# A change to a kernel

A Trainium2 kernel in raw Bass. Each change is traced through the code before it is run; then its result is given, and at the end why.

## The inputs

From the reference program:

~~~python
D_MODEL = 1024
BATCH = 1
SEQ = 1024
DEPTH = 1
HEAD_DIM = 64
BLK = 128
CONV_CH = D_MODEL // 4
CONV_K = 31
SWA_HEADS = 4
SWA_KV_HEADS = 2
SWA_WINDOW = 128
RET_HEADS = 4
RET_QK = 64
RET_V = 128
NSA_HEADS = 4
NSA_CMP_LEN = 32
NSA_CMP_STRIDE = 16
NSA_CMP_HIDDEN = 256
NSA_SLC_LEN = 64
NSA_TOPN = 8
NSA_WINDOW = 512
NSA_FORCE = 1e4
N_EXPERTS = 64
TOP_K = 6
N_GROUPS = 8
TOPK_GROUPS = 4
D_EXPERT = D_MODEL // 4
ROUTE_SCALE = 2.5
MOE_BLK = 128
N_BRANCH = 4
ALPHA = (2 * DEPTH) ** 0.25
BETA = (8 * DEPTH) ** -0.25
LN_EPS = 1e-5
NEG_INF = -1e30
IN_WIDTHS = (
    2 * CONV_CH,
    SWA_HEADS * HEAD_DIM, SWA_KV_HEADS * HEAD_DIM, SWA_KV_HEADS * HEAD_DIM,
    RET_HEADS * RET_QK, RET_HEADS * RET_QK, RET_HEADS * RET_V, RET_HEADS * RET_V,
    NSA_HEADS * HEAD_DIM,
    HEAD_DIM, HEAD_DIM, HEAD_DIM, HEAD_DIM, HEAD_DIM, HEAD_DIM,
    3 * NSA_HEADS,
    N_BRANCH * D_MODEL,
)
kernel_name = 'hybrid_conv_swa_retention_nsa_moe_deepnorm'
~~~

The reference program's inputs, by name, type and shape:

~~~text
x: float32 [1, 1024, 1024]
w_in: float32 [1, 1024, 7308]
conv_dw: float32 [1, 31, 256]
conv_db: float32 [1, 256]
conv_ln_g: float32 [1, 256]
conv_ln_b: float32 [1, 256]
swa_sink: float32 [1, 4]
ret_gn_g: float32 [1, 512]
ret_gn_b: float32 [1, 512]
nsa_pe_k: float32 [1, 32, 64]
nsa_w1_k: float32 [1, 2048, 256]
nsa_w2_k: float32 [1, 256, 64]
nsa_pe_v: float32 [1, 32, 64]
nsa_w1_v: float32 [1, 2048, 256]
nsa_w2_v: float32 [1, 256, 64]
p_conv: float32 [1, 256, 1024]
p_swa: float32 [1, 256, 1024]
p_ret: float32 [1, 512, 1024]
p_nsa: float32 [1, 256, 1024]
w_out: float32 [1, 1024, 1024]
ln1_g: float32 [1, 1024]
ln1_b: float32 [1, 1024]
router_w: float32 [1, 64, 1024]
router_b: float32 [1, 64]
moe_wg: float32 [1, 64, 1024, 256]
moe_wu: float32 [1, 64, 1024, 256]
moe_wd: float32 [1, 64, 256, 1024]
sh_wg: float32 [1, 1024, 256]
sh_wu: float32 [1, 1024, 256]
sh_wd: float32 [1, 256, 1024]
ln2_g: float32 [1, 1024]
ln2_b: float32 [1, 1024]
~~~

## The kernel

This version passes the check below. Parts that the changes do not touch are left out, as marked.

~~~python
from contextlib import ExitStack
import numpy as np
import concourse.bass as bass
from concourse import mybir
F32, F32R, I32, BF16 = mybir.dt.float32, mybir.dt.float32r, mybir.dt.int32, mybir.dt.bfloat16
ALU, ACT, AX = mybir.AluOpType, mybir.ActivationFunctionType, mybir.AxisListType
P = 128
D = 1024
S = 1024
KD = D // P
NT = S // P
HALF = 512
CONV_K, CONV_C = 31, 2
DH = 64
NCMP, CMP_LEN, CMP_STRIDE, CMP_HID = 63, 32, 16, 256
NSLC, SLC = 16, 64
E, NG, TOPG, TOPK, FE = 64, 8, 4, 6, 256
EG = E // NG
ALPHA = float(2 ** 0.25)
EPS = 1e-5
ROUTE = 2.5
BIG = 1e33
NEG = -1e30
SLOPES = [2.0 ** -(i + 1) for i in range(8)]
# ... lines 25 to 30 stand in the diff
            'sh_wg', 'sh_wu', 'sh_wd', 'ln2_g', 'ln2_b']
O_CONV, O_SQ, O_SK, O_SV, O_RQ, O_RK, O_RV, O_RG, O_NQ = 0, 512, 768, 896, 1024, 1280, 1536, 2048, 2560
O_KC, O_KS, O_VS, O_KW, O_VW, O_GT, O_MG = 2816, 2944, 3008, 3072, 3136, 3200, 3212
def constants():
    q = np.arange(P)[:, None].astype(np.float64)
    out = {}
    out['ident'] = np.eye(P)
    j = np.arange(1024)[None, :]
    d = q + 896 - j
    out['dist_sel'] = np.where(d >= 0, d, BIG)
    j = np.arange(640)[None, :]
    d = q + 512 - j
# ... lines 43 to 87 left out
def chunk_list():
# ... lines 89 to 96 left out
    gates = [('merge', (j, b), one(O_MG + b * D + j * P)) for j in range(KD) for b in range(4)]
# ... lines 98 to 249 left out
        self.eng, self.sem, self.n = eng, sem, 0
# ... lines 251 to 254 left out
def front(nc, d, c_ap, c_at, yt, gates, y_done, half_merged, wo_in, piece_in, sem, keep):
    with ExitStack() as ctx:
        work_at = (nc.sbuf_base + 31) // 32 * 32
        def sb(name, shape, dt=F32):
            return ctx.enter_context(nc.sbuf_tensor(name, shape, dt))
# ... lines 260 to 288 left out
        eps = sb('eps', [P, 1])
        bank = [ctx.enter_context(nc.psum_tensor(f'a_bank{i}', [P, HALF], F32)) for i in range(8)]
# ... lines 291 to 298 left out
        x_nat = view(reg_a, 0, NT, D)
# ... lines 300 to 386 left out
        def raw_total(c):
            return sum(16 * len(CHUNKS[k][2]) for k in range(c % 2, c + 1, 2))
# ... lines 389 to 756 left out
        def _(act):
            order = Order(act, act_order)
            def half(c, h):
                kind, i, _ = CHUNKS[c]
                act.wait_ge(half_done, 2 * c + h + 1)
                if kind == 'merge':
# ... lines 763 to 765 left out
                    order.after(act.activation(gate_out[:, m % 2, :], bank[h][:, :], ACT.Tanh, scale=0.5))
# ... lines 767 to 779 left out
                if kind == 'kskw':
                    cols = slice(h * HALF, (h + 1) * HALF)
                    act.activation(k_slc[0:64, cols], bank[h][0:64, :], ACT.Copy)
                    act.activation(k_win[64:128, cols], bank[h][64:128, :], ACT.Copy).then_inc(half_out, 1)
                    return
                f, kw = (ACT.Tanh, dict(scale=0.5)) if kind in ('conv_gate', 'gate') else (ACT.Copy, {})
                act.activation(home(c, h), bank[h][:, :], f, **kw).then_inc(half_out, 1)
            for item in SCHEDULE:
                what = item[0]
                if item == ('xt', 4):
                    act.wait_ge(w_first_in, 16 * len(CHUNKS[0][2]))
                    act.activation(w_hi[:, 0, 0:4, :], w_raw[:, 0, 0:4, :], ACT.Copy).then_inc(w_first_hi, 1)
                if item == ('xt', 8):
                    act.wait_ge(w_in_s[0], raw_total(0))
                    act.activation(w_hi[:, 0, 4:8, :], w_raw[:, 0, 4:8, :], ACT.Copy).then_inc(w_hi_ready, 1)
                if item == ('mm', 2):
                    act.wait_ge(w_in_s[1], raw_total(1))
                    act.activation(w_hi[:, 1, :, :], w_raw[:, 1, :, :], ACT.Copy).then_inc(w_hi_ready, 1)
# ... lines 798 to 802 left out
                elif what == 'xt':
# ... lines 804 to 806 left out
                    act.activation(x_hi[:, k, h * HALF:(h + 1) * HALF], bank[2 + g % 4][:, :], ACT.Copy
                                   ).then_inc(x_hi_ready, 1)
                elif what == 'conv_var':
                    act.wait_ge(eps_ready, 1)
                    act.wait_ge(conv_var_done, 1)
                    for h in range(2):
                        ins = act.activation(conv_r[:, h * HALF:(h + 1) * HALF], bank[4 + h][:, :], ACT.Sqrt,
                                             bias=eps[:, 0:1])
# ... lines 815 to 818 left out
                elif what == 'ret_a':
# ... lines 820 to 825 left out
                    act.activation(v_n[:, s, :, :], T[:, 0:2 * P], ACT.Copy)
                    act.activation(RET[pair]['g'][:, :, n * P:(n + 1) * P],
                                   T[:, 2 * P:4 * P].rearrange('p (e c) -> p e c', e=2), ACT.Copy).then_inc(ret_v_out, 1)
                elif what == 'ret_norm':
                    pair = item[1]
                    act.wait_ge(ret_v_out, NT * (pair + 1))
                    act.activation(RET[pair]['th'], RET[pair]['g'], ACT.Tanh, scale=0.5).then_inc(ret_th, 1)
                    act.wait_ge(ret_mv, pair + 1)
                    act.activation(o_rstd[:, :], o_mv[:, :, 1], ACT.Sqrt, bias=eps[:, 0:1]).then_inc(ret_sd, 1)
                elif what == 'fill':
# ... lines 836 to 843 left out
                    elif kind == 'gate':
                        act.activation(gate_n[:, :, :], B[:, 0:96].rearrange('p (n g) -> p n g', n=NT), ACT.Copy, scale=0.5,
                                       bias=0.5).then_inc(fill_out, 1)
# ... lines 847 to 858 left out
                    act.activation(out, src, ACT.Copy).then_inc(fill_out, 1)
                elif what == 'out':
# ... lines 861 to 866 left out
                    act.activation(out_t[:, n % 2], bank[7][:, 256 * (n % 2):256 * (n % 2) + 256], ACT.Copy
                                   ).then_inc(tile_out, 1)
                elif what == 'exp':
# ... lines 870 to 875 left out
                    if pr['kind'] == 'swa':
                        act.activation(e_sink[:, s:s + 1], sink8[:, h:h + 1], ACT.Exp, scale=0.125,
                                       bias=m_neg[:, s:s + 1])
                    act.activation(soft[s][:, 0:L], soft[s][:, 0:L], ACT.Exp, scale=0.125, bias=m_neg[:, s:s + 1],
                                   accum_out=den[:, s:s + 1]).then_inc(exp_done, 1)
# ... lines 881 to 885 left out
                elif what == 'hidden_t':
                    act.wait_ge(hid_t_done, 1)
                    act.activation(hid[:, :, 0:NCMP],
                                   bank[2][:, 0:256].rearrange('p (j c) -> p j c', j=4)[:, :, 0:NCMP], ACT.Copy
                                   ).then_inc(hid_out, 1)
                elif what == 'compress':
                    act.wait_ge(cmp_done, 1)
                    act.activation(k_cmp[:, 0:NCMP], bank[3][:, 0:NCMP], ACT.Copy)
                    act.activation(v_cmp[0:NCMP, :], bank[4][0:NCMP, 0:DH], ACT.Copy).then_inc(cmp_out, 1)
                elif what == 'cmp_score':
                    n = item[1]
                    act.wait_ge(cmax_done, n + 1)
                    act.activation(cs[:, n % 2, :, :], cs[:, n % 2, :, :], ACT.Exp, scale=0.125).then_inc(cexp_done, 1)
            for i in range(2):
                act.wait_ge(gate_stored[i], 16 * len(gate_index))
            def p_high(j):
# ... lines 902 to 904 left out
                act.activation(p_hi[j % 2][:, :, :], p_raw[j % 2][:, :, :], ACT.Copy).then_inc(p_hi_ready, 1)
            for i, (a, b, cols) in enumerate(PIECES):
# ... lines 907 to 911 left out
                act.activation(y_hi[i // 4][:, a:b, :], y_raw(a, b, cols), ACT.Copy).then_inc(y_hi_ready, 1)
# ... lines 913 to 915 left out
        def _(dve):
            order = Order(dve, dve_order)
            dve.memset(eps[:, :], EPS).then_inc(eps_ready, 1)
            dve.memset(state[:, :, :], 0.0).then_inc(state_zero, 1)
            order.after(dve.memset(conv_h[:, :, 0:CONV_K - 1], 0.0))
            for item in SCHEDULE:
# ... lines 922 to 995 left out
                elif what == 'ret_b':
# ... lines 997 to 1009 left out
                    for e in range(2):
                        dve.bn_stats(o_stats[:, e * NT + n, :], O[:, e * P:(e + 1) * P])
                    dve.tensor_copy(R['v'][:, :, n * P:(n + 1) * P],
                                    O[:, 0:2 * P].rearrange('p (e c) -> p e c', e=2)).then_inc(ret_state, 1)
                elif what == 'ret_norm':
# ... lines 1015 to 1017 left out
                    for j in range(16):
                        ins = dve.bn_aggr(o_mv[:, j, :], o_stats[:, j, :])
# ... lines 1020 to 1163 left out
def back(nc, d, c_at, merged, w_out, work, rings_at, half_merged, wo_in, piece_in, consts_moe, x1d, acc, acc_odd, x1, out, sem):
    with ExitStack() as ctx:
        def sb(name, shape, dt=F32):
            return ctx.enter_context(nc.sbuf_tensor(name, shape, dt))
        x1_n = x1[:, 0:NT * D].rearrange('p (n d) -> p n d', d=D)
        x1_t = x1[:, NT * D + NU * D:2 * NT * D].rearrange('p (t k c) -> p t k c', t=NU, c=P)
        spare = x1[:, 2 * NT * D:2 * NT * D + 2048]
# ... lines 1171 to 1176 left out
        x1_late = sb('x1_late', [P, NT - NU, KD, P])
        assert nc.sbuf_base == late_at + 4 * (NT - NU) * D
        turned_x1 = lambda t: x1_t[:, t, :, :] if t < NU else x1_late[:, t - NU, :, :]
        bank = [ctx.enter_context(nc.psum_tensor(f'e_bank{i}', [P, HALF], F32)) for i in range(8)]
        s_gu = sh[:, 0:4096].rearrange('p (k f) -> p k f', k=KD)
# ... lines 1182 to 1187 left out
        norm1 = sb('norm1', [P, 2 * D])
        g1, b1 = norm1[:, 0:D], norm1[:, D:2 * D]
# ... lines 1190 to 1192 left out
        r_nat, r_t = x1_n[0:E, NT - 1, :], sb('r_t', [P, KD, E])
        eps = sb('b_eps', [P, 1])
        stats, mv, sd = sb('ln_stats', [P, 2, 2, 6]), sb('ln_mv', [P, 2, 2]), sb('ln_sd', [P, 2])
        w_gu = nc.alloc_sbuf_tensor_at('w_gu', [P, 4, 2, KD, FE], F32, offset=rings_at)
        w_d = nc.alloc_sbuf_tensor_at('w_d', [P, 4, 2, D], F32, offset=rings_at + 4 * 2 * KD * S)
# ... lines 1198 to 1200 left out
        tail_gu = w_gu[:, 0, :, :, :].rearrange('p m k f -> p (m k f)').rearrange('p (k f) -> p k f', k=KD)
        tail_d = w_gu[:, 1, 0, :, :].rearrange('p k f -> p (k f)').rearrange('p (k n) -> p k n', k=2)
        d_hi, d_lo, h_hi, h_lo = (nc.alloc_sbuf_tensor_at(name, [P, 2, n], F32R, offset=sh_at + at) for name, n, at in (
            ('d_hi', D, 0), ('d_lo', D, 8 * D), ('h_hi', P, 16 * D), ('h_lo', P, 16 * D + 8 * P)))
        d_hi, d_lo, h_hi, h_lo = d_hi[:, :, :], d_lo[:, :, :], h_hi[:, :, :], h_lo[:, :, :]
        work_at, spare_at = rings_at - 4 * KD * S, rings_at + 4 * (KD * S + 2 * NT * D)
        u_hi = nc.alloc_sbuf_tensor_at('u_hi', [P, 2, 2, 2, FE], F32R, offset=work_at + 4 * 6 * D)
        x_hi = nc.alloc_sbuf_tensor_at('x_g_hi', [P, 2, KD, P], F32R, offset=work_at + 4 * 2 * D)
        x_lo = nc.alloc_sbuf_tensor_at('x_g_lo', [P, 4, P], F32R, offset=sh_at + 16 * D + 16 * P)
        u_lo = [nc.alloc_sbuf_tensor_at(f'u_lo{j}', [P, 2, 2, FE], F32R, offset=at) for j, at in enumerate(
            (sh_at + 20 * D, spare_at))]
        x_gt = work[:, 2048:4096].rearrange('p (s k c) -> p s k c', s=2, c=P)
        wo_hi = nc.alloc_sbuf_tensor_at('wo_hi', [P, 4, D], F32R, offset=rings_at + 4 * 2 * KD * S)
# ... lines 1214 to 1219 stand in the diff
        assert nc.sbuf_base == zero_at + 4 * D
        zero = nc.alloc_sbuf_tensor_at('zero', [P, D], F32, offset=zero_at)[:, :]
        mask, run, pos = (spare[:, 512 * i:512 * (i + 1)].rearrange('p (n e) -> p n e', n=NT) for i in range(3))
        small = lambda at, width: spare[:, 1536 + at:1536 + at + width]
        biased, t8, cand, cut, gate_w = small(0, E), small(64, E), small(128, E + 2), small(194, E + 2), small(260, E)
        gs, cut_g, top_g, top, g_sum = small(324, 12), small(336, 12), small(348, 8), small(356, 8), small(364, 1)
        steps = work[:, 0:512].rearrange('p (e s) -> p e s', s=8)
        info = sb('info', [P, NT, E, 6], BF16)
        table, ends = sb('table', [1, 2 * MAXB + 1], I32), sb('ends', [1, E], I32)
        words = sb('words', [1, MAXB - 4], I32)
        table_f, words_f = work[0:1, 3072:3072 + 2 * MAXB], work[0:1, 3072 + 2 * MAXB:3072 + 3 * MAXB - 4]
        found, idx_f = sb('found', [P, 2, 6]), sb('idx_f', [P, 1])
        row_gate = sb('row_gate', [P, 4])
        idx_kept, idx, idx_out = sb('idx_kept', [P, 2], I32), sb('idx', [P, 2], I32), sb('idx_out', [P, 2], I32)
# ... lines 1234 to 1239 stand in the diff
        r_tr, r_ready, c_order, eps_set = sem('r_tr'), sem('r_ready'), sem('c_order'), sem('b_eps_set')
        mix_done, xa_ready, mv_done, sd_done, pre_read, x1_done = (sem('mix_done'), sem('xa_ready'), sem('mv_done'),
                                                                   sem('sd_done'), sem('pre_read'), sem('x1_done'))
        x1_tr, x1_t_out, router_done, x1_stored = sem('x1_tr'), sem('x1_t_out'), sem('router_done'), sem('x1_stored')
        scored, tail_in = sem('scored'), sem('tail_in')
        wo_hi_ready, wo_lo_ready, m_hi_ready, m_lo_ready = (
            sem(n) for n in ('wo_hi_ready', 'wo_lo_ready', 'm_hi_ready', 'm_lo_ready'))
        d_hi_ready, d_lo_ready, h_hi_ready = sem('d_hi_ready'), sem('d_lo_ready'), sem('h_hi_ready')
        zero_set, zero_in = sem('zero_set'), sem('zero_in')
        scattered = [sem('scattered0'), sem('scattered1')]
        odd_in = [sem(f'odd_in{t}') for t in range(NT)]
# ... lines 1251 to 1255 left out
        s_silu, s_h, s_ht, s_ht_out, s_down, s_y, s_acc_ready = (
            sem(n) for n in ('s_silu', 's_h', 's_ht', 's_ht_out', 's_down', 's_y', 's_acc_ready'))
        acc_in = [sem('acc_in0'), sem('acc_in1')]
        x_scaled, acc_rest, last_done = sem('x_scaled'), sem('acc_rest'), sem('last_done')
# ... lines 1260 to 1262 left out
        oh_ready, idx_done, idx_ready, xt_done, xgt_ready, sg_ready, h_ready, ht_done, ht_ready, \
            y_act, gathers, so_ready = (
                sem(n) for n in ('oh_ready', 'idx_done', 'idx_ready', 'xt_done', 'xgt_ready', 'sg_ready',
                                 'h_ready', 'ht_done', 'ht_ready', 'y_act', 'gathers', 'so_ready'))
        scale_done, normed, gained = sem('scale_done'), sem('normed'), sem('gained')
        ln_in2, mv_done2, sd_done2, row_done, out_stored, f_order = (
            sem(n) for n in ('ln_in2', 'mv_done2', 'sd_done2', 'row_done', 'out_stored', 'f_order'))
        block = ctx.enter_context(nc.Block())
        CREDIT = ((gu_blocks, 2), (d_blocks, 2), (h_ready, 2), (ht_done, 2), (y_act, 1), (xt_done, 1),
# ... lines 1272 to 1279 left out
        def up_weights(slot, j):
            return w_gu[:, bass.ds(slot, 1), :, 4 + 2 * j:6 + 2 * j, :].rearrange('p a m k f -> p (a m) (k f)')
# ... lines 1282 to 1284 left out
        def _(sp):
            def load_up(e, s):
                for m, name in enumerate(('moe_wg', 'moe_wu')):
                    sp.dma_start(w_gu[:, s, m, :, :].rearrange('p k f -> p (k f)'),
# ... lines 1289 to 1314 left out
            sp.dma_start(x1_n[:, 0, :], d['x'][0, 0:P, :]).then_inc(x_in[0], 16)
            sp.dma_start(g1, d['ln1_g'].broadcast_to([P, D])).then_inc(ln_in, 16)
            sp.dma_start(b1, d['ln1_b'].broadcast_to([P, D])).then_inc(ln_in, 16)
            sp.dma_start(cst[:, :], consts_moe).then_inc(e_in, 16)
            sp.dma_start(rb[:, :], d['router_b'].broadcast_to([P, E])).then_inc(e_in, 16)
            for t in range(1, NT):
                if t == NT - 1:
                    sp.wait_ge(r_tr, 1)
                sp.dma_start(x1_n[:, t, :], d['x'][0, t * P:(t + 1) * P, :]).then_inc(x_in[t], 16)
            for i, name in enumerate(('sh_wg', 'sh_wu')):
                sp.dma_start(s_gu[:, :, i * FE:(i + 1) * FE], d[name][0].rearrange('(k p) f -> p k f', p=P)
                             ).then_inc(e_in, 16)
            sp.dma_start(s_d[:, :, :], d['sh_wd'][0].rearrange('(k p) n -> p k n', p=P)).then_inc(e_in, 16)
            for t in range(NT):
                if t == NT - 1:
                    sp.wait_ge(mix_done, NT)
                    load_up(0, 0)
                sp.wait_ge(x1_done, t + 1)
                sp.dma_start(x1d[t * P:(t + 1) * P, :], x1_n[:, t, :]).then_inc(x1_stored, 16)
# ... lines 1334 to 1350 stand in the diff
            step(2, 2, 0)
            step(3, 3, 0)
            with sp.Fori(1, E // 4 - 1) as i:
                for s in range(4):
                    step(4 * i + s, s, i)
            for k in range(E - 4, E):
                step(k, k % 4, k // 4)
                if k == E - 3:
                    sp.wait_ge(gu_blocks, blocks_until(E - 4) + 2)
                    for i, name in enumerate(('sh_wg', 'sh_wu')):
                        sp.dma_start(tail_gu[:, :, i * FE:(i + 1) * FE], d[name][0].rearrange('(k p) f -> p k f', p=P)
                                     ).then_inc(tail_in, 16)
                if k == E - 2:
                    sp.wait_ge(gu_blocks, blocks_until(E - 3) + 2)
                    sp.dma_start(tail_d, d['sh_wd'][0].rearrange('(k p) n -> p k n', p=P)).then_inc(tail_in, 16)
                    sp.dma_start(g2, d['ln2_g'].broadcast_to([P, D])).then_inc(ln_in2, 16)
                    sp.dma_start(b2, d['ln2_b'].broadcast_to([P, D])).then_inc(ln_in2, 16)
            sp.wait_ge(d_blocks, 2 * n + 4)
            sp.wait_ge(scattered[0], 16 * n + 32)
            for t in range(NT):
                sp.dma_start(rows2[:, t, :], acc[t * P:(t + 1) * P, :]).then_inc(acc_row_in[t], 16)
            for t in range(NT - 1):
                sp.wait_ge(row_done, t + 1)
                sp.dma_start(out[0, t * P:(t + 1) * P, :], rows2[:, t, :]).then_inc(out_stored, 16)
            for h in range(2):
                cols = slice(h * HALF, (h + 1) * HALF)
                sp.wait_ge(last_done, h + 1)
                sp.dma_start(out[0, S - P:S, cols], rows2[:, NT - 1, cols]).then_inc(out_stored, 16)
            sp.wait_ge(out_stored, 16 * (NT + 1))
        @block.gpsimd
        def _(pool):
# ... lines 1382 to 1389 left out
            def shared_hidden(t):
                s = t % 2
                pool.wait_ge(s_silu, t + 1)
                if t >= 2:
                    pool.wait_ge(s_ht, t - 1)
                pool.tensor_tensor(hidden[:, s, :], silu[:, s, :], u_sb[:, s, :], ALU.mult).then_inc(s_h, 1)
# ... lines 1396 to 1400 left out
            pool.memset(zero, 0.0).then_inc(zero_set, 1)
            pool.wait_ge(zero_set, 1)
            for t in range(2):
                merged_low(t)
            pool.wait_ge(mix_done, 1)
            pool.dma_start(x1d[S:S + P, :], zero).then_inc(zero_in, 16)
            pool.dma_start(acc[S:S + P, :], zero).then_inc(scattered[0], 16)
            pool.dma_start(acc_odd[S:S + P, :], zero).then_inc(scattered[1], 16)
            for t in range(NT):
                pool.dma_start(acc_odd[t * P:(t + 1) * P, :], zero).then_inc(zero_in, 16)
            for t in range(2, NT):
# ... lines 1412 to 1420 stand in the diff
                    for k in range(2):
                        gather(k, k)
                pool.wait_ge(s_y, t + 1)
                pool.tensor_tensor(s_acc[:, s, :], s_acc[:, s, :], s_row[:, s, :], ALU.add).then_inc(s_acc_ready, 1)
                pool.wait_ge(s_acc_ready, t + 1)
# ... lines 1426 to 1433 stand in the diff
                    gather(1 - s, b + 3)
                pool.wait_ge(y_act, b + 2)
                pool.wait_ge(so_ready, b + 2)
                pool.wait_ge(scattered[s], 16 * i + 16)
                pool.sem_inc(gathers, 1)
                pool.indirect_dma_start(out=(acc, acc_odd)[s][:, :], out_offset=bass.IndirectOffsetOnAxis(ap=idx_out[:, s:s + 1], axis=0),
                                        in_=y_out[:, s, :], in_offset=None, bounds_check=S - 1, oob_is_err=False,
                                        compute_op=ALU.add
                                        ).then_inc(scattered[s], 16)
            pool.wait_ge(zero_in, 16 * NT + 16)
            with pool.Fori(0, n) as i:
# ... lines 1445 to 1453 left out
            for t in range(NT):
                pool.wait_ge(acc_row_in[t], 48)
                pool.dma_start(out=rows2[:, t, :], in_=acc_odd[t * P:(t + 1) * P, :], accum_op=ALU.add).then_inc(odd_in[t], 16)
            pool.wait_ge(ln_in2, 32)
            for t in range(NT - 1):
                pool.wait_ge(gained, t + 1)
                pool.tensor_tensor(rows2[:, t, :], rows2[:, t, :], b2, ALU.add).then_inc(row_done, 1)
        @block.tensor
        def _(pe):
# ... lines 1463 to 1474 left out
                pe.wait_ge(m_lo_ready, t + 1)
                for h in range(2):
                    cols = slice(h * HALF, (h + 1) * HALF)
                    for k in range(4):
                        for i, (m, w) in enumerate(((m_hi[:, t % 2, k, :], wo_hi), (m_hi[:, t % 2, k, :], wo_lo),
                                                    (m_lo[:, k, rows], wo_hi))):
                            ins = pe.matmul(bank[2 * (t % 2) + h][:, :], m, w[:, k, cols], start=False,
                                            stop=k == 3 and i == 2)
                ins.then_inc(mix_done, 1)
            def shared_up(t, part=None):
                s = t % 2
# ... lines 1486 to 1492 stand in the diff
            def shared_turn(t):
                pe.wait_ge(s_h, t + 1)
                if t:
                    pe.wait_ge(s_ht_out, t)
                for j in range(2):
                    ins = pe.transpose(bank[4][:, j * P:(j + 1) * P], hidden[:, t % 2, j * P:(j + 1) * P], ident)
                ins.then_inc(s_ht, 1)
            def shared_down(t):
                if t:
                    pe.wait_ge(s_y, t)
                pe.wait_ge(s_ht_out, t + 1)
                for h in range(2):
                    for j in range(2):
                        ins = pe.matmul(bank[2 + h][:, :], hid_t[t % 2][:, j, :], s_d[:, j, h * HALF:(h + 1) * HALF],
                                        start=j == 0, stop=j == 1)
                ins.then_inc(s_down, 1)
# ... lines 1509 to 1516 left out
            def up(blk, s, e, part):
# ... lines 1518 to 1525 left out
                for k in range(4 * part, 4 * part + 4):
# ... lines 1527 to 1532 left out
                    else:
                        ins = pe.matmul(out, x_gt[:, s, k, :],
                                        w_gu[:, bass.ds(e & 3, 1), :, k, :].rearrange('p a m f -> p (a m) f'),
# ... lines 1536 to 1538 left out
            def down(b, s):
                pe.wait_ge(d_lo_ready, 2 * b + 2)
                pe.wait_ge(ht_ready, b + 2)
                pe.wait_ge(y_act, b + 1)
# ... lines 1543 to 1568 left out
            def router(t):
# ... lines 1570 to 1573 left out
                for k in range(KD):
                    ins = pe.matmul(bank[6][:, t * E:(t + 1) * E], turned_x1(t)[:, k, :], r_t[:, k, :],
                                    start=k == 0, stop=k == KD - 1)
                ins.then_inc(router_done, 1)
            def turn_x1(t):
# ... lines 1579 to 1581 left out
                for k in range(KD):
                    ins = pe.transpose(bank[4 + k // 4][:, (k % 4) * P:(k % 4 + 1) * P], x1_n[:, t, k * P:(k + 1) * P],
                                       ident1[:, :])
                ins.then_inc(x1_tr, 1)
            def blocks():
                pe.wait_ge(ek_done, 1)
                for i in range(2):
                    pe.matmul(bank[5][0:1, i * MAXB:(i + 1) * MAXB], ek[:, i:i + 1], ident, start=True, stop=True)
                pe.matmul(bank[5][0:1, 2 * MAXB:2 * MAXB + 1], ek[:, 2:3], const('ones')[:, 0:1], start=True,
                          stop=True).then_inc(tab_done, 1)
            def tail_turn(t):
                pe.wait_ge(s_h, t + 1)
                for j in range(2):
                    ins = pe.transpose(bank[6 + t % 2][:, j * P:(j + 1) * P],
                                       hidden[:, t % 2, j * P:(j + 1) * P], ident)
# ... lines 1597 to 1603 stand in the diff
                        ins = pe.matmul(bank[2 + 2 * (t % 2) + h][:, :], tail_t[:, t % 2, j, :],
                                        tail_d[:, j, h * HALF:(h + 1) * HALF], start=j == 0, stop=j == 1)
                ins.then_inc(s_down, 1)
            pe.wait_ge(half_merged, 2 * KD)
            pe.wait_ge(wo_in, 64)
            rows_out(0)
            pe.wait_ge(id_in, 32)
            for k in range(KD):
                ins = pe.transpose(bank[7][:, k * E:(k + 1) * E], r_nat[:, k * P:(k + 1) * P], ident1[0:E, 0:E])
            ins.then_inc(r_tr, 1)
            for t in range(NT - 1):
                rows_out(t + 1)
# ... lines 1616 to 1622 left out
            shared_up(0)
# ... lines 1624 to 1627 left out
            shared_up(1, 0)
            router(NT - 1)
            shared_up(1, 1)
            shared_turn(0)
            shared_up(2, 0)
            counts(NT - 2)
            counts(NT - 1)
            shared_up(2, 1)
            shared_down(0)
            blocks()
            shared_turn(1)
            shared_up(3, 0)
            n = trips(pe)
            e_first = [expert_of(pe, blk) for blk in range(3)]
            find(0, 0, e_first[0])
            find(1, 1, e_first[1])
# ... lines 1644 to 1658 stand in the diff
                    e_up, e_find = w & 63, (w >> 6) & 63
                pe.wait_ge(h_ready, b + 3)
                pe.wait_ge(ht_ready, b + 1)
                for j in range(2):
                    ins = pe.transpose(bank[6][:, j * P:(j + 1) * P],
                                       hidden[:, s, :].rearrange('p (c k) -> p k c', k=2)[:, j, :], ident)
# ... lines 1665 to 1671 stand in the diff
                    find(b + 3, 1 - s, e_find)
                if ahead1:
                    up(b + 1, 1 - s, e_up, 1)
                if ahead:
                    turn(b + 2, s, 16 * i + 32)
                down(b, s)
            turn(1, 1, 16)
            pe.wait_ge(words_ready, 1)
            with pe.Fori(0, n) as i:
                for s in range(2):
# ... lines 1682 to 1693 stand in the diff
            tail_down(6)
            tail_turn(7)
            tail_down(7)
        @block.scalar
        def _(act):
            def turned(blk, s):
                act.wait_ge(xt_done, blk + 2)
                act.wait_ge(gu_blocks, blk + 1)
                high = x_gt if isinstance(blk, int) and blk == 0 else x_hi
                act.activation(x_gt[:, s, 0:4, :], bank[4][:, :].rearrange('p (k c) -> p k c', k=4), ACT.Copy)
                act.activation(high[:, s, 4:8, :], bank[5][:, :].rearrange('p (k c) -> p k c', k=4), ACT.Copy
                               ).then_inc(xgt_ready, 1)
            def up_high(slot, j):
                act.activation(up_part(u_hi[:, j, :, :, :]), up_weights(slot, j), ACT.Copy).then_inc(u_hi_ready, 1)
# ... lines 1708 to 1711 left out
            def x1_turned(t):
                act.wait_ge(x1_tr, t + 1)
                for h in range(2):
                    ins = act.activation(turned_x1(t)[:, 4 * h:4 * h + 4, :],
                                         bank[4 + h][:, :].rearrange('p (k c) -> p k c', k=4), ACT.Copy)
# ... lines 1717 to 1720 left out
            def shared_gated(t):
                s = t % 2
                act.wait_ge(s_gu_done, t + 1)
                if t >= 2:
                    act.wait_ge(s_h, t - 1)
                act.activation(silu[:, s, :], bank[s][:, 0:FE], ACT.Silu)
                act.activation(u_sb[:, s, :], bank[s][:, FE:2 * FE], ACT.Copy).then_inc(s_silu, 1)
            def merged_high(t):
                if t >= 2:
                    act.wait_ge(mix_done, t - 1)
                act.activation(m_hi[:, t % 2, :, :], merged[:, 4:8, t * P:(t + 1) * P], ACT.Copy).then_inc(m_hi_ready, 1)
# ... lines 1732 to 1734 left out
            for k in range(4):
                act.activation(wo_hi[:, k, :], w_out[:, 4 + k, :], ACT.Copy).then_inc(wo_hi_ready, 1)
            merged_high(1)
            act.wait_ge(r_tr, 1)
            act.activation(r_t[:, :, :], bank[7][:, :].rearrange('p (k e) -> p k e', e=E), ACT.Copy).then_inc(r_ready, 1)
            act.wait_ge(eps_set, 1)
            for t in range(NT):
                act.wait_ge(x_in[t], 32)
                act.activation(x1_n[:, t, :], x1_n[:, t, :], ACT.Copy, scale=ALPHA).then_inc(xa_ready, 1)
                if t:
                    x1_turned(t - 1)
                if 2 <= t < NT - 1:
                    scored_rows(t - 2)
                act.wait_ge(mv_done, t + 1)
                act.activation(sd[:, t % 2:t % 2 + 1], mv[:, t % 2, 1:2], ACT.Sqrt, bias=eps[:, 0:1]).then_inc(sd_done, 1)
                if t + 2 < NT:
                    merged_high(t + 2)
            scored_rows(NT - 3)
            scored_rows(NT - 2)
            x1_turned(NT - 1)
            scored_rows(NT - 1)
# ... lines 1756 to 1771 stand in the diff
                act.wait_ge(s_down, t + 1)
                for h in range(2):
                    ins = act.activation(s_acc[:, s, h * HALF:(h + 1) * HALF], bank[2 + h][:, :], ACT.Copy)
                ins.then_inc(s_y, 1)
# ... lines 1776 to 1782 stand in the diff
            gated(0, 0)
            def tail_gated(t):
                act.wait_ge(s_gu_done, t + 1)
                act.activation(silu[:, t % 2, :], bank[t % 2][:, 0:FE], ACT.Silu).then_inc(s_silu, 1)
            def tail_turned(t):
                act.wait_ge(s_ht, t + 1)
                act.activation(tail_t[:, t % 2, :, :], bank[6 + t % 2][:, 0:2 * P].rearrange(
                    'p (j c) -> p j c', j=2), ACT.Copy).then_inc(s_ht_out, 1)
            def down_high(b, e):
                act.wait_ge(d_landed, e + 1)
                act.wait_ge(d_blocks, b + 2)
                for j in range(2):
                    act.activation(d_hi[:, j, :], w_d[:, bass.ds(e & 3, 1), j, :].rearrange('p a f -> p (a f)'), ACT.Copy
                                   ).then_inc(d_hi_ready, 1)
            def body(b, s, i, ahead1=True, ahead=True):
                w = word_of(act, b)
                down_high(b, w & 63)
                act.wait_ge(ht_done, b + 3)
                act.activation(h_hi, bank[6][:, 0:2 * P].rearrange('p (j c) -> p j c', j=2), ACT.Copy
                               ).then_inc(h_hi_ready, 1)
# ... lines 1803 to 1809 stand in the diff
                    turned(b + 2, s)
                    up_high((w >> 6) & 3, 1)
                act.wait_ge(d_blocks, b + 3)
                act.wait_ge(scattered[s], 16 * i + 16)
                act.activation(y_out[:, s, 0:HALF], bank[2][:, :], ACT.Copy)
                act.activation(y_out[:, s, HALF:D], bank[3][:, :], ACT.Copy).then_inc(y_act, 1)
            act.wait_ge(words_ready, 1)
            turned(1, 1)
            with act.Fori(0, n) as i:
                for s in range(2):
# ... lines 1820 to 1853 stand in the diff
            order = Order(dve, d_order)
            X = order.after
            dve.memset(eps[:, :], EPS).then_inc(eps_set, 1)
            dve.memset(cand[:, E:E + 2], 1e30)
            dve.memset(gs[:, NG:12], 1e30)
            def normed1(t):
                s, row = t % 2, x1_n[:, t, :]
                dve.wait_ge(mix_done, t + 1)
                dve.wait_ge(xa_ready, t + 1)
                for h in range(2):
                    cols = slice(h * HALF, (h + 1) * HALF)
                    ins = dve.scalar_tensor_tensor(row[:, cols], bank[2 * s + h][:, :], 0.5, row[:, cols], ALU.mult, ALU.add)
                ins.then_inc(pre_read, 1)
                dve.wait_ge(pre_read, t + 1)
                for h in range(2):
                    ins = dve.bn_stats(stats[:, s, h, :], row[:, h * HALF:(h + 1) * HALF])
                X(ins)
                dve.bn_aggr(mv[:, s, :], stats[:, s, :, :]).then_inc(mv_done, 1)
                dve.wait_ge(sd_done, t + 1)
                X(dve.reciprocal(sd[:, s:s + 1], sd[:, s:s + 1]))
                X(dve.tensor_scalar(row, row, mv[:, s, 0:1], sd[:, s:s + 1], ALU.subtract, ALU.mult))
# ... lines 1875 to 1983 left out
            def hide(blk, s):
                dve.wait_ge(sg_ready, blk + 1)
                dve.wait_ge(ht_done, blk + 1)
# ... lines 1987 to 2036 left out
            rows(2, 0)
            up_low(1, expert_of(dve, 1) & 3)
            hide(0, 0)
            one_hots(3, 1)
            row_low(1, 1)
            dve.wait_ge(words_ready, 1)
            with dve.Fori(0, n) as i:
                for s in range(2):
                    body(2 * i + s, s, i)
            def tail_hidden(t):
                dve.wait_ge(s_silu, t + 1)
                dve.tensor_tensor(hidden[:, t % 2, :], bank[t % 2][:, FE:2 * FE], silu[:, t % 2, :], ALU.mult
# ... lines 2049 to 2060 stand in the diff
                dve.wait_ge(sd_done2, t + 1)
                X(dve.reciprocal(sd[:, s:s + 1], sd[:, s:s + 1]))
                dve.scalar_tensor_tensor(shift[:, t:t + 1], mv[:, s, 0:1], -1.0, sd[:, s:s + 1], ALU.mult, ALU.mult)
                dve.tensor_copy(scale[:, t:t + 1], sd[:, s:s + 1]).then_inc(scale_done, 1)
            def gain(t):
                dve.wait_ge(normed, t + 1)
# ... lines 2067 to 2087 stand in the diff
                    gain(t - 2)
            scales(NT - 1)
            gain(NT - 2)
            dve.wait_ge(normed, NT)
            for h in range(2):
                cols = slice(h * HALF, (h + 1) * HALF)
                X(dve.tensor_tensor(rows2[:, NT - 1, cols], rows2[:, NT - 1, cols], g2[:, cols], ALU.mult))
                dve.tensor_tensor(rows2[:, NT - 1, cols], rows2[:, NT - 1, cols], b2[:, cols], ALU.add).then_inc(last_done, 1)
def program(nc, d, consts, c_at, consts_moe, e_at, out):
    yt = nc.dram_tensor('yt', (10, P, S), F32, kind='Internal').ap()
    gates = nc.dram_tensor('gates', (KD, 4, P, S), F32, kind='Internal').ap()
    x1d = nc.dram_tensor('x1d', (S + P, D), F32, kind='Internal').ap()
    acc, acc_odd = (nc.dram_tensor(k, (S + P, D), F32, kind='Internal').ap() for k in ('acc', 'acc_odd'))
    with ExitStack() as ctx:
        def sem(name):
            return ctx.enter_context(nc.semaphore(name))
# ... lines 2104 to 2115 left out
        x1 = ctx.enter_context(nc.sbuf_tensor('x1', [P, 2 * KD * S + 2048], F32))
# ... lines 2117 to 2119 left out
def kernel(**inputs):
# ... lines 2121 to 2127 left out
    out = nc.dram_tensor('out_0', (1, S, D), F32, kind='ExternalOutput').ap()
# ... lines 2129 to 2131 left out
~~~

## The check

Each version is built for the chip and then run in the instruction-level simulator with its race detector on. The run must end, and the outputs must be finite and agree with the reference within bounds. A version can fail by a data race, a semaphore race, a deadlock, NaN or inf, wrong values, a read of memory that it has not written, or a refusal by the build. The simulator fills memory that was never written with NaN and refuses most reads of bytes that still belong to an earlier tile. The race detector takes semaphore waits and drains, with what follows from them, as order. Queue order serves between TensorE's matmuls and transposes, except in the row-tile case below; on another engine it does not order a compute instruction's write after an earlier compute instruction's read, whatever the distance. It also counts as data races, when nothing orders them, two engines on one PSUM bank and 32-partition quadrant, reads included; two matmuls from different row tiles of one tiling mode into one bank and quadrant; and two Pool instructions in which different Q7 cores both read or both write the same 16 partitions, the cores being counted from each operand's start partition. A wait on an engine's compute instruction covers its earlier compute instructions. Most reads of SBUF or PSUM bytes last written under another tensor's name are refused, padding included.

## Change 1, to the kernel above

~~~diff
--- before.py
+++ after.py
@@ -25,6 +25,8 @@
 SLOPE_SWA, SLOPE_NSA = SLOPES[:4], SLOPES[4:]
 MAXB = 128
 NU = NT // 2
+NM = NU + 1
+BY_ACT = (0, 2, 4)
 IN_NAMES = ['x', 'w_in', 'conv_dw', 'conv_db', 'conv_ln_g', 'conv_ln_b', 'swa_sink', 'ret_gn_g', 'ret_gn_b',
             'nsa_pe_k', 'nsa_w1_k', 'nsa_w2_k', 'nsa_pe_v', 'nsa_w1_v', 'nsa_w2_v', 'p_conv', 'p_swa', 'p_ret',
             'p_nsa', 'w_out', 'ln1_g', 'ln1_b', 'router_w', 'router_b', 'moe_wg', 'moe_wu', 'moe_wd',
@@ -1214,6 +1216,7 @@
         wo_lo = nc.alloc_sbuf_tensor_at('wo_lo', [P, 4, D], F32R, offset=rings_at + 4 * 4 * D)
         m_hi = nc.alloc_sbuf_tensor_at('m_hi', [P, 2, 4, P], F32R, offset=late_at + 4 * (NT - NU - 1) * D)
         m_lo = nc.alloc_sbuf_tensor_at('m_lo', [P, 4, S], F32R, offset=work_at + 4 * 4 * S)
+        squares = w_gu[:, 2, 0, 0:4, :].rearrange('p k f -> p (k f)')
         g2, b2 = (w_gu[:, 1, 1, 4 * i:4 * i + 4, :].rearrange('p k f -> p (k f)') for i in range(2))
         zero_at = (nc.sbuf_base + 31) // 32 * 32
         one_hot = sb('one_hot', [P, 2, NT, P], BF16)
@@ -1234,6 +1237,8 @@
         rows2 = x1[:, NT * D:2 * NT * D].rearrange('p (n d) -> p n d', d=D)
         tail_t = u_sb.rearrange('p s (j c) -> p s j c', j=2)
         scale, shift = sb('ln2_scale', [P, NT]), sb('ln2_shift', [P, NT])
+        sums = sb('ln2_sums', [P, NT, 2])
+        row_sum, row_mean = sem('row_sum'), sem('row_mean')
         e_in, s_gu_done = sem('early_in'), sem('s_gu_done')
         x_in = acc_row_in = piece_in
         ln_in, id_in = sem('ln_in'), sem('id_in')
@@ -1334,17 +1339,17 @@
             load_up(1, 1)
             load_down(0, 0)
             load_down(1, 1)
-            for t in range(NU, NT):
-                sp.wait_ge(x_scaled, t - NU + 1)
+            for t in range(NM, NT):
+                sp.wait_ge(x_scaled, t - NM + 1)
                 sp.dma_start(acc[t * P:(t + 1) * P, :], x1_n[:, t, :]).then_inc(acc_rest, 16)
             up_landed(0, 0)
             up_landed(1, 0)
             down_landed(0, 0)
-            sp.wait_ge(s_y, NU)
+            sp.wait_ge(s_y, NM)
             load_up(2, 2)
             load_down(2, 2)
             load_down(3, 3)
-            sp.wait_ge(acc_rest, 16 * (NT - NU))
+            sp.wait_ge(acc_rest, 16 * (NT - NM))
             load_up(3, 3)
             n = trips(sp)
             step(1, 1, 0)
@@ -1412,9 +1417,9 @@
                 merged_low(t)
             pool.wait_ge(mix_done, NT)
             shared_hidden(0)
-            for t in range(NU):
+            for t in range(NM):
                 s = t % 2
-                if t + 1 < NU:
+                if t + 1 < NM:
                     shared_hidden(t + 1)
                 if t == 1:
                     pool.wait_ge(x1_stored, 16 * NT)
@@ -1426,8 +1431,8 @@
                 pool.dma_start(acc[t * P:(t + 1) * P, :], s_acc[:, s, :]).then_inc(acc_in[s], 16)
             gather(0, 2)
             for s in range(2):
-                pool.wait_ge(acc_in[s], 16 * NU // 2)
-            pool.wait_ge(acc_rest, 16 * (NT - NU))
+                pool.wait_ge(acc_in[s], 16 * ((NM + 1 - s) // 2))
+            pool.wait_ge(acc_rest, 16 * (NT - NM))
             n = trips(pool)
             def body(b, s, i, ahead=True):
                 if ahead:
@@ -1486,7 +1491,7 @@
                 if t >= 2 and part != 1:
                     pe.wait_ge(s_silu, t - 1)
                 for k in range(KD) if part is None else range(4 * part, 4 * part + 4):
-                    ins = pe.matmul(bank[s][:, :], turned_x1(t)[:, k, :], (s_gu if t < NU else tail_gu)[:, k, :], start=k == 0,
+                    ins = pe.matmul(bank[s][:, :], turned_x1(t)[:, k, :], (s_gu if t < NM else tail_gu)[:, k, :], start=k == 0,
                                     stop=k == KD - 1)
                 if part != 0:
                     ins.then_inc(s_gu_done, 1)
@@ -1597,7 +1602,7 @@
                 ins.then_inc(s_ht, 1)
             def tail_down(t):
                 pe.wait_ge(s_ht_out, t + 1)
-                if t >= NU + 2:
+                if t >= NM + 2:
                     pe.wait_ge(s_y, t - 1)
                 for h in range(2):
                     for j in range(2):
@@ -1644,15 +1649,18 @@
             shared_up(3, 1)
             shared_down(1)
             shared_turn(2)
+            shared_up(4)
             shared_down(2)
             shared_turn(3)
             shared_down(3)
-            pe.wait_ge(s_ht_out, NU)
+            shared_turn(4)
+            shared_down(4)
+            pe.wait_ge(s_ht_out, NM)
             turn(0, 0, 16)
             find(2, 0, e_first[2])
             for part in range(2):
                 up(0, 0, e_first[0], part)
-            pe.wait_ge(s_y, NU)
+            pe.wait_ge(s_y, NM)
             def body(b, s, i, ahead1=True, ahead=True):
                 if ahead1:
                     w = word_of(pe, b + 1)
@@ -1665,7 +1673,7 @@
                 ins.then_inc(ht_done, 1)
                 if not ahead1:
                     pe.wait_ge(tail_in, 48)
-                    shared_up(NU)
+                    shared_up(NM)
                 if ahead1:
                     up(b + 1, 1 - s, e_up, 0)
                 if ahead:
@@ -1682,12 +1690,9 @@
                     body(2 * i + s, s, i)
             body(2 * n, 0, n, ahead=False)
             body(2 * n + 1, 1, n, ahead1=False, ahead=False)
-            shared_up(5)
-            tail_turn(4)
-            pe.wait_ge(y_act, 2 * n + 3)
-            tail_down(4)
             shared_up(6)
             tail_turn(5)
+            pe.wait_ge(y_act, 2 * n + 3)
             tail_down(5)
             shared_up(7)
             tail_turn(6)
@@ -1756,16 +1761,17 @@
             act.wait_ge(x1_done, NT)
             shared_gated(0)
             act.wait_ge(x1_stored, 16 * NT)
-            for t in range(NU):
+            for t in range(NM):
                 s = t % 2
                 act.wait_ge(s_ht, t + 1)
                 if t >= 2:
                     act.wait_ge(s_down, t - 1)
                 act.activation(hid_t[t % 2], bank[4][:, 0:2 * P].rearrange('p (j c) -> p j c', j=2), ACT.Copy
                                ).then_inc(s_ht_out, 1)
-                if t + 1 < NU:
+                if t + 1 < NM:
                     shared_gated(t + 1)
-                act.activation(x1_n[:, NU + t, :], x1_n[:, NU + t, :], ACT.Copy, scale=ALPHA).then_inc(x_scaled, 1)
+                if t < NT - NM:
+                    act.activation(x1_n[:, NM + t, :], x1_n[:, NM + t, :], ACT.Copy, scale=ALPHA).then_inc(x_scaled, 1)
                 if t >= 2:
                     act.wait_ge(acc_in[s], 16 * (t // 2))
                 act.activation(s_row[:, s, :], x1_n[:, t, :], ACT.Copy, scale=ALPHA)
@@ -1776,7 +1782,7 @@
             turned(0, 0)
             n = trips(act)
             e_one = expert_of(act, 1)
-            act.wait_ge(s_acc_ready, NU)
+            act.wait_ge(s_acc_ready, NM)
             act.wait_ge(gu_landed, e_one + 1)
             for j in range(2):
                 up_high(e_one & 3, j)
@@ -1803,7 +1809,7 @@
                 if ahead1:
                     gated(b + 1, 1 - s)
                 else:
-                    tail_gated(NU)
+                    tail_gated(NM)
                 if ahead:
                     act.wait_ge(gu_landed, ((w >> 6) & 63) + 1)
                     up_high((w >> 6) & 3, 0)
@@ -1820,34 +1826,45 @@
                     body(2 * i + s, s, i)
             body(2 * n, 0, n, ahead=False)
             body(2 * n + 1, 1, n, ahead1=False, ahead=False)
+            def row_sums(t):
+                act.wait_ge(odd_in[t], 16)
+                act.activation(rows2[:, t, :], rows2[:, t, :], ACT.Copy, accum_out=sums[:, t, 0:1]).then_inc(row_sum, 1)
+                act.wait_ge(row_mean, BY_ACT.index(t) + 1)
+                act.activation(squares, rows2[:, t, :], ACT.Square, scale=-1.0, bias=mv[:, t % 2, 0:1],
+                               accum_out=sums[:, t, 1:2]).then_inc(mv_done2, 1)
             def deviation(t):
                 act.wait_ge(mv_done2, t + 1)
-                act.activation(sd[:, t % 2:t % 2 + 1], mv[:, t % 2, 1:2], ACT.Sqrt, bias=eps[:, 0:1]).then_inc(sd_done2, 1)
+                if t in BY_ACT:
+                    act.activation(sd[:, t % 2:t % 2 + 1], sums[:, t, 1:2], ACT.Sqrt, scale=1.0 / D, bias=eps[:, 0:1]
+                                   ).then_inc(sd_done2, 1)
+                else:
+                    act.activation(sd[:, t % 2:t % 2 + 1], mv[:, t % 2, 1:2], ACT.Sqrt, bias=eps[:, 0:1]).then_inc(sd_done2, 1)
             def normal(t):
                 act.wait_ge(scale_done, t + 1)
                 act.activation(rows2[:, t, :], rows2[:, t, :], ACT.Identity, scale=scale[:, t:t + 1],
                                bias=shift[:, t:t + 1]).then_inc(normed, 1)
-            tail_gated(5)
-            tail_turned(4)
-            act.wait_ge(s_h, NU + 1)
             tail_gated(6)
             tail_turned(5)
+            act.wait_ge(s_h, NM + 1)
+            tail_gated(7)
+            tail_turned(6)
+            row_sums(0)
             deviation(0)
             deviation(1)
             normal(0)
+            act.wait_ge(s_down, NM + 1)
+            tail_turned(7)
+            normal(1)
+            row_sums(2)
             deviation(2)
-            normal(1)
             deviation(3)
             normal(2)
-            act.wait_ge(s_h, NU + 2)
-            tail_gated(7)
-            act.wait_ge(s_down, NU + 1)
-            tail_turned(6)
-            act.wait_ge(s_down, NU + 2)
-            tail_turned(7)
+            normal(3)
+            row_sums(4)
             for t in range(4, NT):
                 deviation(t)
-                normal(t - 1)
+                if t > 4:
+                    normal(t - 1)
             normal(NT - 1)
         @block.vector
         def _(dve):
@@ -2049,12 +2066,11 @@
                                   ).then_inc(s_h, 1)
             body(2 * n, 0, n, ahead=False)
             body(2 * n + 1, 1, n, ahead1=False, ahead=False)
-            dve.wait_ge(ht_done, 2 * n + 3)
-            tail_hidden(4)
             dve.wait_ge(ht_done, 2 * n + 4)
             tail_hidden(5)
-            dve.wait_ge(s_ht, NU + 1)
             tail_hidden(6)
+            dve.wait_ge(s_ht, NM + 1)
+            tail_hidden(7)
             dve.wait_ge(ln_in2, 32)
             def scales(t):
                 s = t % 2
@@ -2067,21 +2083,23 @@
                 dve.tensor_tensor(rows2[:, t, :], rows2[:, t, :], g2, ALU.mult).then_inc(gained, 1)
             for t in range(NT):
                 s = t % 2
-                if t == 5:
-                    dve.wait_ge(s_ht, NU + 2)
-                    tail_hidden(7)
-                dve.wait_ge(odd_in[t], 16)
-                if t >= NU:
+                if t not in BY_ACT:
+                    dve.wait_ge(odd_in[t], 16)
+                if t >= NM:
                     dve.wait_ge(s_down, t + 1)
                     for h in range(2):
                         cols = slice(h * HALF, (h + 1) * HALF)
                         ins = dve.tensor_tensor(rows2[:, t, cols], rows2[:, t, cols], bank[2 + 2 * s + h][:, :], ALU.add)
                     ins.then_inc(s_y, 1)
                     dve.wait_ge(s_y, t + 1)
-                for h in range(2):
-                    ins = dve.bn_stats(stats[:, s, h, :], rows2[:, t, h * HALF:(h + 1) * HALF])
-                X(ins)
-                dve.bn_aggr(mv[:, s, :], stats[:, s, :, :]).then_inc(mv_done2, 1)
+                if t in BY_ACT:
+                    dve.wait_ge(row_sum, BY_ACT.index(t) + 1)
+                    dve.tensor_scalar(mv[:, s, 0:1], sums[:, t, 0:1], 1.0 / D, None, ALU.mult).then_inc(row_mean, 1)
+                else:
+                    for h in range(2):
+                        ins = dve.bn_stats(stats[:, s, h, :], rows2[:, t, h * HALF:(h + 1) * HALF])
+                    X(ins)
+                    dve.bn_aggr(mv[:, s, :], stats[:, s, :, :]).then_inc(mv_done2, 1)
                 if t:
                     scales(t - 1)
                 if t >= 2:
~~~

### Trace

**Step 1. The diff, hunk by hunk.**
- Constants: `NM = NU + 1` = 5, `BY_ACT = (0, 2, 4)`.
- `squares`: 1024 floats of `w_gu` slot 2. New `sums` [P, 8, 2], and semaphores `row_sum` and `row_mean`.
- SP: scaled rows are now 5..7, and the waits become `s_y` 5 and `acc_rest` 48.
- Pool: shared rows run 0..4, and the `acc_in` totals are reworked.
- PE: `s_gu` serves t=4. `shared_up(4)`, `shared_turn(4)` and `shared_down(4)` become early (banks 0, 4, 2 and 3). The tail covers 5, 6 and 7.
- ACT: early loop to 5, `tail_gated(5)` in the last body, new `row_sums`, and the tail reordered.
- DVE: `tail_hidden` 5, 6, 7. Statistics of rows 0, 2 and 4 are split with ACT.

**Step 2. Early rows.** Do the scaled rows match the stored ones? ACT scales `x1_n[:, NM + t, :]` under `if t < NT - NM`, so t=0,1,2 gives rows 5,6,7. SP waits `x_scaled` 1,2,3 for the same rows. Row 4 goes through `s_row` at t=4 (s=0). The Pool totals are `16*((5+1-0)//2)` = 48 for rows 0,2,4 and `16*((5+1-1)//2)` = 32 for rows 1,3. The counts agree.

**Step 3. Reuse of row 4's bytes.** `x1_at` follows from `spare_at` as `rings_at` + 32 KiB, so `w_gu` slot 2 lies on `x1_n` rows 0..3 and slot 3 on rows 4..7. `load_up(3, 3)` overwrites row 4, which ACT reads for `s_row`. SP first passes `sp.wait_ge(s_y, NM)`. The fifth `s_y` is on an ACT instruction issued after that read, and a wait covers earlier ACT instructions. Rows 5..7 are held by `acc_rest` 48. This is ordered.

**Step 4. `s_gu` and banks for t=4.** `shared_up(4)` writes bank 0 after `s_silu` 3, and ACT's evacuation of row 2 carries that third increment. `turn(0, 0, 16)` writes bank 4 after `s_ht_out` 5. ACT reaches `up_high` only after `s_acc_ready` 5, which implies `s_down` 5, so the shared weights are finished with before `d_hi` and the later pieces land on them. The bodies of `up_low` and `row_low` are left out.

**Step 5. The tail matmuls.** `shared_up(5)` in the last body writes bank 1, after `h_ready` b+3. `tail_gated(5)` writes `silu[:, 1]`, after ACT's `ht_done` b+3. `shared_up(6)` needs `s_silu` 5, already given by row 4. `tail_turn(5)` uses bank 7, (6) bank 6 and (7) bank 7, the last behind `s_ht_out` 6. `tail_down(5)` writes banks 4 and 5, (6) banks 2 and 3 after `y_act` 2n+3, and (7) banks 4 and 5 after `s_y` 6. `tail_hidden(7)` rewrites `hidden[:, 1]` after `s_ht` 6, which is `tail_turn(5)`. No conflict appears.

**Step 6. `squares`.** Its bytes are slot 2, last used for expert 62. ACT has passed `s_gu_done` for `shared_up(5)`, which PE issues after every `up`, so PE's reads are over. The last load into the slot depends on `step`, which is left out. `squares` is only written. Between two such writes ACT waits on `mv_done2`, so ACT's own order is not the only thing separating them. Shape: 4 x 256 = 1024, equal to a row.

**Step 7. Arithmetic of the split statistics.** Copy with an accumulator gives the row's sum in `sums[:, t, 0:1]`. DVE multiplies by 1/D into `mv[:, s, 0:1]`. Square of (-x + mean) summed, then Sqrt with scale 1/D and bias eps, gives the deviation. The page "ScalarE: Activation LUTs" of the Trainium skill has scale and bias applied before the function and allows a per-partition bias, so the formula is right. Rows 0, 2 and 4 take no tail addition, since 4 < NM.

**Step 8. Who raises `mv_done2`?** ACT raises it on Square for t=0,2,4, and DVE on `bn_aggr` for t=1,3,5,6,7. Can DVE's t=1 arrive before ACT's t=0? After `row_mean` 1, DVE at t=0 skips `scales` and enters t=1. It waits only for `odd_in[1]`, then runs `bn_stats` and `bn_aggr` with the increment. Nothing there waits for Square of row 0. `deviation(0)` waits `mv_done2` 1, and either increment can meet it, while it reads `sums[:, 0, 1:2]`. That is a possible semaphore race. In time, Square starts at about the moment DVE starts row 1, so its increment may well come first. The same shape recurs at t=2 with `mv_done2` 3 against DVE's t=3.

**Step 9. Waits between ACT and DVE in the tail, by hand.** ACT's order is `row_sums(0)`, `deviation(0)`, `deviation(1)`, `normal(0)`, `wait s_down 6`, `tail_turned(7)`, `normal(1)`, `row_sums(2)`.
- DVE t=0: waits `row_sum` 1, raises `row_mean` to 1.
- DVE t=1: `bn_aggr`, then `scales(0)` waits `sd_done2` 1 and raises `scale_done` to 1.
- ACT: `normal(0)` waits `scale_done` 1 and passes. `s_down` 6 comes from `tail_down(5)`. `tail_turned(7)` needs `s_ht` 8, from `tail_turn(7)` behind `s_h` 8, and DVE gave `tail_hidden(7)` before its loop. All pass.
- ACT: `normal(1)` runs `act.wait_ge(scale_done, t + 1)`, that is 2.

Who raises `scale_done` to 2? Only `scales(1)`, called at DVE t=2 by `if t: scales(t - 1)`.

**Step 10. DVE at t=2.** Before `scales(1)` stands `dve.wait_ge(row_sum, BY_ACT.index(t) + 1)`, which is 2 for t=2. `row_sum` is raised only in `row_sums`, once per call. Its second increment belongs to `row_sums(2)`, which ACT issues after `normal(1)`. So ACT waits for `scale_done` 2 while DVE waits for `row_sum` 2, and each producer is behind the other's wait. No other engine raises either semaphore. The old order had no such wait: DVE made row 2's statistics alone and then reached `scales(1)`. The cycle does not depend on data or timing. The same knot stands at `normal(3)` before `row_sums(4)`.

**Step 11. After the block.** `normed` stays at 1, so DVE gives no `gained` beyond the rows it has passed. Pool's `row_done` and SP's stores stop, and the run cannot end.

**Step 12. Weighing.** Two faults stand. The shared use of `mv_done2` is met earlier in the program, but it turns on how the increments fall or how the detector reports them. The cycle between `normal(1)` and `row_sums(2)` is certain on every schedule. The forecast is a deadlock, with a semaphore race as the second candidate.

Verdict before the run: it deadlocks (chance of passing: 2 in 100).

### Result

The version failed with a semaphore race.

~~~text
SemaphoreRace: DVE (I-13607) increments semaphore 215:mv_done2 from 1 to 2 and is not ordered after Activation (I-12392)'s wait for it >= 1, which can be met by Activation (I-12390) (incremented it to 1) and also by this update: on hardware the wait may pass after either.
~~~

## Trying a fix

Step 8 found it: Activation I-12390 is row 0's Square, I-12392 `deviation(0)`'s wait, and DVE I-13607 row 1's `bn_aggr`. The increments need separate counters; the ACT total becomes `row_sum`. Step 10's cycle, hidden behind this, is cured by two swaps.

~~~diff
--- before.py
+++ after.py
@@ -1832,7 +1832,10 @@
                 act.wait_ge(row_mean, BY_ACT.index(t) + 1)
                 act.activation(squares, rows2[:, t, :], ACT.Square, scale=-1.0, bias=mv[:, t % 2, 0:1],
-                               accum_out=sums[:, t, 1:2]).then_inc(mv_done2, 1)
+                               accum_out=sums[:, t, 1:2]).then_inc(row_sum, 1)
             def deviation(t):
-                act.wait_ge(mv_done2, t + 1)
+                if t in BY_ACT:
+                    act.wait_ge(row_sum, 2 * BY_ACT.index(t) + 2)
+                else:
+                    act.wait_ge(mv_done2, t + 1 - sum(a < t for a in BY_ACT))
                 if t in BY_ACT:
                     act.activation(sd[:, t % 2:t % 2 + 1], sums[:, t, 1:2], ACT.Sqrt, scale=1.0 / D, bias=eps[:, 0:1]
@@ -1855,11 +1858,11 @@
             act.wait_ge(s_down, NM + 1)
             tail_turned(7)
+            row_sums(2)
             normal(1)
-            row_sums(2)
             deviation(2)
             deviation(3)
             normal(2)
+            row_sums(4)
             normal(3)
-            row_sums(4)
             for t in range(4, NT):
                 deviation(t)
@@ -2094,5 +2097,5 @@
                     dve.wait_ge(s_y, t + 1)
                 if t in BY_ACT:
-                    dve.wait_ge(row_sum, BY_ACT.index(t) + 1)
+                    dve.wait_ge(row_sum, 2 * BY_ACT.index(t) + 1)
                     dve.tensor_scalar(mv[:, s, 0:1], sums[:, t, 0:1], 1.0 / D, None, ALU.mult).then_inc(row_mean, 1)
                 else:
~~~

`row_sum` now rises only on ACT: 1, 3, 5 by Copy, 2, 4, 6 by Square, which follows DVE's wait through `row_mean`. `mv_done2` counts DVE's rows 1, 3, 5, 6 and 7 as 1 to 5. Each swapped `row_sums` precedes the `normal` whose scale DVE makes afterwards, so both cycles open. Reuse of `mv` and `sd` stays behind `scale_done`, `sd_done2` and DVE's `X(ins)` after `bn_stats`. The remaining risk is `squares` on slot 2, because `step` is left out. Chance of passing: 83 in 100.

The patched version passed the check.

The run confirms the patched version as a whole; it was not run on a chip, and no run tested the two swaps alone. The patch cures the race: `mv_done2` is left to DVE, and `row_sum` to ACT. By the code the swaps also open both wait cycles. `normal(1)` and `normal(3)` now stand behind the Squares of rows 2 and 4. The split statistics stay.

## Why change 1 failed

The deciding rule is the message's: an increment that can also meet a wait must be ordered. It is safe when it is ordered after the wait, or after the increments that the wait counted; DVE's row 1 was ordered after neither. Before the change DVE alone raised `mv_done2`, row by row, so a later row's increment always followed the counted one.

The second fault, read from the code, has its own rule: two engines must not each wait for an increment that the other issues only after its own wait.

On a chip, if DVE came first, `Sqrt` could read `sums[:, 0, 1:2]` before the accumulator had landed. The Vector engine page measured a stale read of a ScalarE accumulator output used as the next instruction's scale. The Square is probably finished before DVE's row, so harm from this race alone is unclear (not run). Separately, the version's wait cycle would stop a chip by the code.

The trace in hindsight. Step 8 found the reported pair. Step 12 went wrong: it said the race "turns on how the increments fall or how the detector reports them" and put the cycle first because it is certain on every schedule. Yet Activation's own increment came first in that run and the race was still reported, so missing order alone is enough. ACT issues `deviation(0)` before `normal(1)`, where it would stick, and DVE's row 1 also precedes its row 2 wait, so the race comes first.

The cycle in steps 9 and 10 stands by the code; no run showed it, since the check stopped earlier. Step 11 is loose: `gain(0)` stands after `scales(1)`, so `gained` stays at 0.

To carry over. When part of a loop's work moves to another engine but keeps raising the old counter, list the producer of each increment and check whether an increment that a wait does not count can also meet it, being ordered neither after the wait nor after the increments that it counts. Rank such a race by where its wait and increments stand relative to any later deadlock, since an unordered pair is reported even when the increments happen to fall well.
